# A change to a kernel

A Trainium2 kernel in raw Bass. Each change is traced through the code before it is run; then its result is given, and at the end why.

## The inputs

From the reference program:

~~~python
D_MODEL = 1024
BATCH = 1
SEQ = 512
DEPTH = 2
N_MIXERS = 2
HEAD_DIM_A = 64
DIL_GROUPS = ((128, 1), (512, 4), (2048, 16))
HEADS_PER_GROUP_A = 6
N_HEADS_A = HEADS_PER_GROUP_A * len(DIL_GROUPS)
WIDTH_A = N_HEADS_A * HEAD_DIM_A
N_BUCKETS = 32
T5_MAX_DISTANCE = 1024
N_HEADS_B = 16
QK_NOPE_DIM = 64
QK_ROPE_DIM = 32
V_HEAD_DIM = 64
Q_LORA_RANK = 256
KV_LORA_RANK = 128
WIDTH_B = N_HEADS_B * V_HEAD_DIM
IN_B = Q_LORA_RANK + KV_LORA_RANK + QK_ROPE_DIM + WIDTH_B
ROPE_THETA = 10000.0
Q_BLOCK = 128
DEPTH_A = (DEPTH + N_MIXERS - 1) // N_MIXERS
DEPTH_B = DEPTH // N_MIXERS
DEEPNORM_ALPHA = (2.0 * DEPTH) ** 0.25
DEEPNORM_BETA = (8.0 * DEPTH) ** -0.25
LN_EPS = 1e-5
RMS_EPS = 1e-6
NEG_INF = -1e30
DEPTH_2 = 4
N_MIXERS_2 = 3
N_CONV_LAYERS = (DEPTH_2 + 2) // 3
N_POOL_LAYERS = (DEPTH_2 + 1) // 3
N_ATTN_LAYERS = DEPTH_2 // 3
CONV_WIDTH = 3
POOL_WINDOWS = (2, 4, 8, 16)
N_POOL_GROUPS = len(POOL_WINDOWS)
POOL_GROUP_CH = D_MODEL // N_POOL_GROUPS
def setup_inputs(seed=0):
    out = dict(first_inputs(seed))
    for name, value in second_inputs(seed + 1).items():
        if name != "x":
            out[name + "_2"] = value
    return out
def setup_inputs(seed=0):
    import zlib
    import numpy as np
    out = dict(_drawn_inputs(seed))
    spreads = {}
    factors = {'rel_bias': 8.0,
     'ada_b': 8.0,
     'a_w_in': 3.252,
     'a_w_out': 3.664,
     'b_q_norm': 8.0,
     'b_w_uq': 6.154,
     'b_kv_norm': 8.0,
     'lambda_k1_2': 8.0}
    for name, (base, spread) in spreads.items():
        noise = np.random.default_rng([zlib.crc32(name.encode()), seed]).standard_normal(out[name].shape)
        drawn = base * np.exp(spread * noise) if base else spread * noise
        out[name] = __import__('jax').numpy.asarray(drawn.astype(out[name].dtype))
    for name, factor in factors.items():
        out[name] = (out[name] * factor).astype(out[name].dtype)
    return out
~~~

## The kernel

This version passes the check below. Parts that the changes do not touch are left out, as marked.

~~~python
import math
from contextlib import ExitStack
import numpy as np
import concourse.bass as bass
from concourse import mybir
from concourse.alu_op_type import AluOpType as ALU
ACT = mybir.ActivationFunctionType
AX = mybir.AxisListType
F32 = mybir.dt.float32
F32R = mybir.dt.float32r
P = 128
S = 512
D = 1024
KD = D // P
QB = S // P
GROUPS = ((128, 1), (512, 4), (2048, 16))
NG = len(GROUPS)
# ... lines 18 to 30 left out
DC = 128
FF = 2816
KF = FF // P
FFN_LAYERS = 4
# ... lines 35 to 39 left out
DOWN_BANKS = (4, 5, 2, 3)
C_OUT_BANKS = (0, 1, 5, 6, 2, 3, 0, 1)
LAST = HC - 1
TPC = 8
CW = TPC * P
RING = 4
# ... lines 46 to 51 left out
A_CH = 13
# ... lines 53 to 71 left out
BASE = {}
_n = 0
for _name, _k in STAGES:
    BASE[_name] = _n
    _n += _k
N_USED = _n
N_CHUNKS = -(-(N_USED + RING - 1) // RING) * RING
COLS = {}
_n = 0
for _name, _k in [("c", 8), ("ada_b", 48), ("ln_g", 16), ("ln_b", 16), ("norm_g", 128), ("conv_w", 48),
                  ("pool_scale", 8), ("q_norm", 2), ("kv_norm", 1), ("subln", 2), ("lam", 4)]:
# ... lines 83 to 88 stand in the diff
BIAS_K = 48
SPAN = 2 * 32 - 1
A_BIAS = 31 * SPAN
# ... lines 92 to 96 left out
LATE_SLOTS = 3
# ... lines 98 to 109 left out
def norm_col(layer, which, t):
    return COLS["norm_g"] + (layer * 4 + which) * KD + t
class Chain:
    def __init__(self, eng, sem):
        self.eng, self.sem, self.base, self.n = eng, sem, 0, 0
# ... lines 115 to 118 left out
    def later(self, ins):
        self.n += 1
        ins.then_inc(self.sem, 1)
    def sync(self):
        self.eng.wait_ge(self.sem, self.base + self.n)
# ... lines 124 to 135 left out
        chain.base, chain.n = start + count * per, 0
def build(nc, stream, ada_w, xT, cols, table, onehot, rope, inv_count, windows, ada_late, out):
# ... lines 138 to 145 left out
    u_hi = sb("u_hi", [P, KD, S], F32R)
    u_lo_at = place["at"]
    u_lo = sb("u_lo", [P, KD, S], F32R)
    y = sb("y", [P, KD, S], F32, at=u_lo_at)
    w_hi = sb("w_hi", [P, RING, CW], F32R)
# ... lines 151 to 154 left out
    w_raw = sb("w_raw", [P, RING, CW])
    par = sb("par", [P, N_COLS])
    mod = sb("mod", [P, 48])
    sc = sb("sc", [P, KD])
    ident = sb("ident", [P, P])
    ones = sb("ones", [P, P])
    eps_ln = sb("eps_ln", [P, 1])
    eps_rms = sb("eps_rms", [P, 1])
    col = sb("col", [P, 32])
    sqx_at = place["at"]
    sqx = sb("sqx", [P, 2, S])
    acc = sb("acc", [P, S], at=sqx_at)
    acc2 = sb("acc2", [P, S], at=sqx_at + 4 * S)
    sq = sb("sq", [P, 2, S])
# ... lines 169 to 175 left out
        at = {"n": arena + start}
# ... lines 177 to 248 left out
    ps = nc.alloc_psum_tensor("ps", [P, 8, S], F32)
# ... lines 250 to 253 left out
    def sem(name):
        return nc.alloc_semaphore(name)
    landed = [sem(f"chunk_landed{i}") for i in range(RING)]
    hi_ready = sem("chunk_hi_ready")
    lo_ready = sem("chunk_lo_ready")
    chunk_used = sem("chunk_used")
# ... lines 260 to 288 left out
    u_ready = sem("u_ready")
    acc_ready = sem("acc_ready")
    sums_done = sem("sums_done")
    dev_ready = sem("dev_ready")
    x_done = sem("x_done")
    sq_ready = sem("sq_ready")
    sq_used = sem("sq_used")
    y_last_sq = sem("last_output_squared")
    y_sums = sem("output_square_columns")
    y_factor = sem("output_factor_columns")
    y_spread = sem("output_factor_spread")
# ... lines 300 to 313 left out
    out_evac = sem("out_evac")
# ... lines 315 to 317 left out
    conv_done = sem("conv_done")
# ... lines 319 to 370 left out
    c_v_turned = sem("head_values_turned")
    c_v_out = sem("head_values_ready")
# ... lines 373 to 378 stand in the diff
        sp.dma_start(w_raw[:, slot, :], stream[c]).then_inc(landed[slot], 16)
    def split_hi(act, c0, step=0):
        slot = c0 % RING
        act.wait_ge(landed[slot], 16 * (c0 // RING + 1) + step * (16 // RING))
        if c0 >= RING:
            act.wait_ge(chunk_used, min(c0 - RING + 1, N_USED) + step)
        nc.scalar.activation(w_hi[:, slot, :], w_raw[:, slot, :], ACT.Copy).then_inc(hi_ready, 1)
    def chunk_tiles(slot, t):
        return w_hi[:, slot, t * P:(t + 1) * P], w_lo[:, slot, t * P:(t + 1) * P]
    def product(o, w, v, start, stop):
        nc.tensor.matmul(o, w[0], v[0], start=start, stop=False)
        nc.tensor.matmul(o, w[0], v[1], start=False, stop=False)
        return nc.tensor.matmul(o, w[1], v[0], start=False, stop=stop)
    def u_parts(k):
        return u_hi[:, k, :], u_lo[:, k, :]
    def m_parts(k):
        return m_hi[:, k, :], m_lo[:, k, :]
    def group(pe, o, c0, step, tiles, before=None, done=None, start=True, stop=True):
        seen = None
        for n, (c, t, parts) in enumerate(tiles):
            if c != seen:
                if t == 0:
                    pe.wait_ge(lo_ready, c0 + c + 1 + step)
                seen = c
            if before:
                before(n)
            last = n == len(tiles) - 1
            mm = product(o, chunk_tiles((c0 + c) % RING, t), parts, start and n == 0, stop and last)
            if last and done is not None:
                mm.then_inc(done, 1)
            elif last or tiles[n + 1][0] != c:
                mm.then_inc(chunk_used, 1)
# ... lines 411 to 426 left out
    def block_sums(pe, b, src, first, last):
        for r in range(QB):
            mm = pe.matmul(bank(b, P, at=r * P), src[:, r * P:(r + 1) * P], ones[:, :],
                           start=first and r == 0, stop=last and r == QB - 1)
        return mm
    def summed(b):
        return bank(b).rearrange("p (r e) -> p r e", r=QB)[:, :, 0]
    def keep_busy(pe, b, count, width):
        for _ in range(count):
            pe.matmul(bank(b, width), ones[:, :], bass.AP(ident, 0, [[P, P], [0, width // P], [1, P]]),
                      start=True, stop=True)
    def pe_factor(pe, n):
        pe.wait_ge(acc_ready, n.up("acc"))
        block_sums(pe, 7, acc, True, False)
# ... lines 441 to 446 stand in the diff
        for b in range(QB):
# ... lines 448 to 454 stand in the diff
    def dve_rs(dve, ch, n, dst):
        dve.wait_ge(dev_ready, n)
        ch(nc.vector.reciprocal(dst, dst))
    class Tally(dict):
        def up(self, name, k=1):
            self[name] = self.get(name, 0) + k
            return self[name]
    with nc.Block() as block:
# ... lines 463 to 532 left out
        def _(pool):
# ... lines 534 to 538 left out
            nc.gpsimd.affine_select(out=ident[:, :], in_=ident[:, :], compare_op=ALU.not_equal, fill=1.0,
                                    base=0, pattern=[[-1, P]], channel_multiplier=1).then_inc(consts_made, 1)
            def four(i):
                for s in range(RING):
                    pool.wait_ge(hi_ready, i * RING + s + 1)
                    for half in (slice(0, CW // 2), slice(CW // 2, CW)):
                        ins = nc.gpsimd.tensor_tensor(w_lo[:, s, half], w_raw[:, s, half], w_hi[:, s, half].bitcast(F32),
# ... lines 546 to 549 left out
        def _(pe):
# ... lines 551 to 570 left out
            def layernorm_sums(layer):
                pe.wait_ge(acc_ready, n.up("acc"))
# ... lines 573 to 576 left out
                pe.wait_ge(out_evac, KD * (layer + 1))
                block_sums(pe, 7, x[:, KD - 1, :], False, True).then_inc(ln_sum, 1)
                pe.wait_ge(ln_sq_ready, KD * (layer + 1))
                block_sums(pe, 6, sq[:, 1, :], False, True).then_inc(ln_sq_summed, 1)
                pe.wait_ge(ln_d, layer + 1)
                spread_column(4, 4)
# ... lines 583 to 592 stand in the diff
                            pe.wait_ge(lo_ready, c0 + j + 1)
                        product(bank(j), chunk_tiles((c0 + j) % RING, k), u_parts(k), k == 0, False)
                for j in range(4):
                    for k in range(KD - late, KD):
                        if j == 0:
                            pe.wait_ge(u_ready, n["u"] - KD + k + 1)
                        mm = product(bank(j), chunk_tiles((c0 + j) % RING, k), u_parts(k), False, k == KD - 1)
                    mm.then_inc(chunk_used, 1)
                    if j == 2 and squares:
                        pe_sums(pe, n.up("acc"), acc[:, :])
# ... lines 603 to 914 left out
            for j in range(2 * QB):
                b, half = j // 2, j % 2
                if j >= 4:
                    pe.wait_ge(v_ready, V0 + j - 3)
                slot, w = BASE["b_v"] % RING, slice(half * S, (half + 1) * S)
# ... lines 920 to 925 left out
            for i in range(NB_BLOCKS):
                p, step = i // 8, i % 8
# ... lines 928 to 934 left out
                if p + 1 < NPAIR:
                    if step == 0:
                        b_queries(p + 1, 0)
                    if step == 4:
                        b_queries(p + 1, 1)
                if p and step == 6:
# ... lines 941 to 947 stand in the diff
                        if k == order[0]:
                            pe.wait_ge(lo_ready, base + m + 1)
                        mm = product(bank(m), chunk_tiles((base + m) % RING, k), m_parts(k), k == order[0], k == order[-1])
                        if k == order[-1]:
                            mm.then_inc(chunk_used, 1)
# ... lines 953 to 965 stand in the diff
                              [(0, k, u_parts(k)) for k in range(KD)])
                column(2, 4, 0)
                pe.wait_ge(h_done, layer * KF + 1)
                column(3, 0, 0)
                def up(it):
                    for f in range(2):
                        pe.wait_ge(h_done, layer * KF + (2 if f == 0 and is_first(it) else 3 + f) + 2 * it)
                        column(4 + f, 2 - 2 * f, 4 * it)
# ... lines 974 to 991 left out
                def last_group():
                    pe.wait_ge(out_evac, OUT_BEFORE_FFN[layer] + KD - 4)
                    c0 = BASE[f"down{layer}"] + 3 * (KD - 1)
# ... lines 995 to 1013 left out
                def down(it):
                    first = is_first(it)
                    for j in range(4):
                        if layer == FFN_LAYERS - 1 and it == 1 and j == 3:
                            last_group()
                            return
                        if not first:
                            pe.wait_ge(out_evac, OUT_BEFORE_FFN[layer] + 4 * it + j - 3)
# ... lines 1022 to 1036 stand in the diff
                        if not (first and c < 2):
                            pe.wait_ge(conv_read, which * KD + 4 * it + c - 1)
                        for j in range(3):
                            if first and 3 * c + j < 4:
                                continue
                            group(pe, bank(3 * (c % 2) + j), BASE[f"conv_in{which}"] + 3 * c + j, it * 12,
# ... lines 1043 to 1050 stand in the diff
                slot, w0 = (BASE["pool"] + g // 2) % RING, g % 2 * S
                at = slice(b * P, (b + 1) * P)
                for k in range(2):
                    w = slice(w0 + 2 * P * k, w0 + 2 * P * (k + 1))
                    mm = product(bank(POOL_Z_BANKS[4 * (g // 2) + b], 2 * P, at=2 * P * (g % 2)),
                                 (u_hi[:, 2 * g + k, at], u_lo[:, 2 * g + k, at]),
# ... lines 1057 to 1059 left out
            for k in range(KD):
                pe.wait_ge(u_ready, n["u"] - KD + k + 1)
# ... lines 1062 to 1096 left out
                if m >= 2:
                    pool_sum(m - 2)
            pool_sum(KD - 2)
# ... lines 1100 to 1106 stand in the diff
                    pe.wait_ge(c_sq, 2 * hd + e + 1)
                    mm = block_sums(pe, 7, sq[:, e, :], e == 0, e == 1)
                mm.then_inc(c_sums, 1)
# ... lines 1110 to 1175 left out
                    mm = product(bank(C_OUT_BANKS[m]), chunk_tiles((BASE["c_out"] + m) % RING, k), m_parts(k),
                                 k == 0, k == KD - 1)
# ... lines 1178 to 1235 left out
            for m in range(4, KD):
                if m >= 6:
                    pe.wait_ge(out_evac, OUT_BEFORE_C + m - 5)
# ... lines 1239 to 1246 stand in the diff
        @block.scalar
        def _(act):
            n = Tally()
            act.dma_start(par[:, :], cols).then_inc(const_landed, 16)
            act.dma_start(tab[0:HOT_ROWS, :], table).then_inc(tab_landed, 16)
            act.wait_ge(const_landed, 16)
            nc.scalar.activation(sc[:, :], par[:, COLS["c"]:COLS["c"] + KD], ACT.Silu).then_inc(c_silu, 1)
            split_hi(act, 0)
            begun = set()
# ... lines 1256 to 1261 left out
            def ada_parts():
                for t in range(KD):
# ... lines 1264 to 1266 left out
                    for dst in (u_hi[:, t, :], tmp[:, t % 2, :]):
                        nc.scalar.activation(dst, x[:, t, :], ACT.Identity, scale=mod[:, 32 + t:33 + t],
                                             bias=mod[:, 24 + t:25 + t]).then_inc(u_hi_ready, 1)
# ... lines 1270 to 1425 left out
            def layernorm_parts(layer, stage, next_ada, next_scaled):
# ... lines 1427 to 1431 left out
                nc.scalar.activation(col[:, 12:12 + QB], col[:, 12:12 + QB], ACT.Sqrt,
                                     bias=eps_ln[:, 0:1]).then_inc(dev_ready, 1)
                if next_ada:
                    ada_parts()
                if next_scaled is not None:
                    scaled_parts(*next_scaled)
            def x_square_to_add(t):
                if t >= 5:
                    act.wait_ge(sq_used, n.get("squ", 0) + t - 3)
                nc.scalar.activation(x_square_tile(t) if t else acc[:, :], x[:, t, :], ACT.Square).then_inc(sq_ready, 1)
                if t == KD - 1:
# ... lines 1443 to 1453 stand in the diff
                    else:
                        x_square(t)
                    if windows_at is not None and t >= windows_at:
                        g = t - windows_at
                        act.wait_ge(win_landed, 16)
                        nc.scalar.activation(win[:, g, :], win_raw[:, g, :], ACT.Copy).then_inc(win_ready, 1)
# ... lines 1460 to 1499 left out
            for j in range(2 * QB):
                b, half = j // 2, j % 2
# ... lines 1502 to 1508 left out
            for i in range(NB_BLOCKS):
                p, step = i // 8, i % 8
# ... lines 1511 to 1532 left out
            def out_squares(stage):
                for m in range(KD):
# ... lines 1535 to 1541 stand in the diff
                nc.scalar.activation(sq[:, 1, :], bank(b), ACT.Square).then_inc(y_last_sq, 1)
            def out_square(m):
                act.wait_ge(out_evac, n["out"] + m + 1)
                square_slot()
                nc.scalar.activation(sq[:, m % 2, :], y[:, m, :], ACT.Square).then_inc(sq_ready, 1)
            n["out"] = 2 * KD
            def finish(nxt, stage):
                n.up("out", KD)
                if nxt is not None:
                    begin(stage)
                act.wait_ge(y_sums, n.up("last"))
                nc.scalar.activation(col[:, 12:12 + QB], summed(7), ACT.Sqrt, bias=eps_rms[:, 0:1],
                                     scale=1.0 / D).then_inc(dev_ready, 1)
                if stage == "pool":
                    act.dma_start(win_raw[:, :, :], windows).then_inc(win_landed, 16)
                    act.dma_start(inv[:, :, :], inv_count).then_inc(inv_landed, 16)
                if nxt is not None:
                    scaled_parts(*nxt, windows_at=4 if stage == "pool" else None)
            def ffn(layer, nxt, stage=None):
                def up(it):
                    first = is_first(it)
                    for f in range(2):
                        if not first:
                            chunk(f"up{layer}", 2 * f, 4 * it)
                        elif f == 0:
                            for c in range(3):
                                chunk(f"up{layer}", c, 0)
                            dev_of_added(rs_x, eps_rms)
                            chunk(f"up{layer}", 3, 0)
                        act.wait_ge(g_scaled, layer * KF + 2 * it + f + 1)
                        nc.scalar.activation(tmp[:, f, :], tmp[:, f, :], ACT.Silu).then_inc(g_silu, 1)
# ... lines 1573 to 1586 stand in the diff
                        halves = nxt is None and m == KD - 1
                        for c in range(3):
# ... lines 1589 to 1595 stand in the diff
                down(0)
# ... lines 1597 to 1605 stand in the diff
                def in_body(it):
                    first = is_first(it)
                    for c in range(4):
                        for j in range(3):
                            chunk(f"conv_in{which}", 3 * c + j, 12 * it)
                            if first and c == 0 and j == 2:
# ... lines 1612 to 1618 stand in the diff
            nc.scalar.activation(col[:, 24:24 + QB], summed(7), ACT.Sqrt, bias=eps_rms[:, 0:1],
                                 scale=1.0 / D).then_inc(dev_ready, 1)
            act.wait_ge(pool_rs, 1)
            for q in range(2 * QB):
# ... lines 1623 to 1626 left out
                nc.scalar.activation(m_hi[:, q, :], bank(POOL_Z_BANKS[q]), ACT.Copy,
                                     scale=col[:, 24 + q % QB:25 + q % QB]).then_inc(z_hi_ready, 1)
            chunk("pool", 1)
            for m in range(KD):
                out_square(m)
            n.up("out", KD)
            begin("up1")
# ... lines 1634 to 1640 stand in the diff
            chunk("c_in", 1)
            chunk("c_in", 2)
            dev_of_added(rs_x, eps_rms)
            chunk("c_in", 3)
            chunk("c_in", 4)
# ... lines 1646 to 1660 left out
            def c_norm(hd):
# ... lines 1662 to 1665 left out
                nc.scalar.activation(col[:, 12:12 + QB], summed(7), ACT.Sqrt, bias=eps_rms[:, 0:1],
                                     scale=1.0 / (2 * DC)).then_inc(dev_ready, 1)
            for hd in range(HC):
# ... lines 1669 to 1688 left out
                if hd < LAST:
                    for j in range(8, 11):
                        chunk("c_in", 6 * hd + j)
                c_turned(hd, 3)
            c_norm(LAST)
            for m in range(KD):
                if m:
# ... lines 1696 to 1703 stand in the diff
            for c in range(N_USED + RING - 1, N_CHUNKS):
                split_hi(act, c)
        @block.vector
        def _(dve):
# ... lines 1708 to 1758 left out
            def late_rows(c):
# ... lines 1760 to 1766 left out
                else:
                    ins = nc.vector.scalar_tensor_tensor(out=a, in0=late_ring[:, slot, :], scalar=sc[:, k:k + 1], in1=a,
# ... lines 1769 to 1928 left out
            def layernorm(layer, nxt_scaled):
# ... lines 1930 to 1943 left out
                for t in range(KD):
                    g0, b0 = COLS["ln_g"] + 8 * layer + t, COLS["ln_b"] + 8 * layer + t
# ... lines 1946 to 1958 left out
                if nxt_scaled is None:
                    first_lo(KD - 1)
                    n.up("u", KD)
                    dve.wait_ge(u_ready, n["u"])
                next_parts(nxt_scaled, KD)
            def add_square(dst, t, last):
                dve.wait_ge(sq_ready, n.up("sq"))
                nc.vector.tensor_tensor(dst[:, :], dst[:, :], sq[:, t % 2, :], ALU.add).then_inc(sq_used, 1)
# ... lines 1967 to 1978 stand in the diff
                dve.wait_ge(sq_ready, n.up("sq", 2 if t == 1 else 1))
                nc.vector.tensor_tensor(acc[:, :], acc[:, :], x_square_tile(t),
                                        ALU.add).then_inc(sq_used, 2 if t == 1 else 1)
# ... lines 1982 to 1993 stand in the diff
                    add_x_square(2)
                elif added and t == KD:
                    for k in range(3, KD):
                        add_x_square(k)
# ... lines 1998 to 2008 left out
            c0 = BASE["b_lat"]
# ... lines 2010 to 2056 left out
            def b_key_lo(p, hh):
                dve.wait_ge(k_hi_ready, 2 * p + hh + 1)
                r = slice(64 * hh, 64 * hh + 64)
                ins = nc.vector.tensor_tensor(kb_lo[r, p % 2, hh, :], ps[r, 7, :], kb_hi[r, p % 2, hh, :].bitcast(F32),
# ... lines 2061 to 2093 left out
            for i in range(NB_BLOCKS):
                p, step = i // 8, i % 8
# ... lines 2096 to 2132 left out
            def finish(layer, which, nxt):
                f = n.up("fin")
                c = col[:, 12:12 + QB]
                dve.wait_ge(dev_ready, n.up("dev"))
                nc.vector.reciprocal(c, c).then_inc(y_factor, 1)
                dve.wait_ge(y_spread, f)
                factor = bank(6)
                def scaled_y(t):
                    g0 = norm_col(layer, which, t)
                    ch.later(nc.vector.scalar_tensor_tensor(out=tmp[:, 2 + t % 2, :], in0=y[:, t, :],
                                                            scalar=par[:, g0:g0 + 1], in1=factor, op0=ALU.mult,
                                                            op1=ALU.mult))
                scaled_y(0)
                for t in range(KD):
                    ch.sync()
                    nc.vector.tensor_tensor(x[:, t, :], x[:, t, :], tmp[:, 2 + t % 2, :], ALU.add).then_inc(x_done, 1)
# ... lines 2149 to 2154 stand in the diff
                n.up("out")
                if m < KD - 1:
                    nc.vector.tensor_copy(y[:, m, :], bank(b)).then_inc(out_evac, 1)
                    add_square(acc, m, m == KD - 2)
                else:
# ... lines 2160 to 2166 stand in the diff
                    dve.wait_ge(chunk_used, c1 + 1)
                    nc.vector.tensor_tensor(tmp[:, f, :], bank(at), rs_x[:, :], ALU.mult).then_inc(g_scaled, 1)
                    dve.wait_ge(chunk_used, c1 + 2)
                    ch(nc.vector.tensor_tensor(tmp[:, 2 + f, :], bank(at + 1), rs_x[:, :], ALU.mult))
                    dve.wait_ge(g_silu, layer * KF + fi + 1 + step)
# ... lines 2172 to 2175 left out
                def up(it):
                    for f in range(2):
                        column(4 + f, 2 - 2 * f, f, 2 * it)
                rounds(dve, (KF - 4) // 2, up, ch)
                ch(nc.vector.memset(acc[:, :], 0.0))
                def finish_half(half):
# ... lines 2182 to 2187 left out
                    factor = bank(6 - half, 2 * P, at=2 * P * half)
                    def scaled_y(t):
                        g0 = norm_col(layer, 3, t)
                        ch.later(nc.vector.scalar_tensor_tensor(out=tmp[:, 2 + t % 2, w], in0=y[:, t, w],
                                                                scalar=par[:, g0:g0 + 1], in1=factor, op0=ALU.mult,
                                                                op1=ALU.mult))
                    scaled_y(0)
                    for t in range(KD):
                        ch.sync()
                        ins = nc.vector.tensor_tensor(x[:, t, w], x[:, t, w], tmp[:, 2 + t % 2, w], ALU.add)
                        if half:
                            ins.then_inc(x_done, 1)
                        else:
                            ch.later(ins)
                        if t + 1 < KD:
                            scaled_y(t + 1)
                def down(it):
                    for j in range(4):
                        m = 4 * it + j
                        if layer == FFN_LAYERS - 1 and m == KD - 1:
# ... lines 2208 to 2220 stand in the diff
                        ci = 4 * it + c
                        c1 = BASE[f"conv_in{which}"] + 3 * ci
                        for j in range(3):
                            dve.wait_ge(chunk_used, c1 + j + 1)
                            ins = nc.vector.tensor_tensor(cv[:, j, :], bank(3 * (c % 2) + j), rs_x[:, :], ALU.mult)
# ... lines 2226 to 2233 left out
                        ch(nc.vector.scalar_tensor_tensor(out=cv[:, 2, 0:S - 1], in0=cv[:, 1, 1:S],
                                                          scalar=par[:, bass.ds(w0 + 16, 1)], in1=cv[:, 2, 0:S - 1],
                                                          op0=ALU.mult, op1=ALU.add))
                        ch(nc.vector.tensor_tensor(cv[:, 2, :], cv[:, 2, :], cv[:, 0, :], ALU.mult))
                        ch(nc.vector.tensor_copy(m_hi[:, ci, :], cv[:, 2, :]))
                        nc.vector.tensor_tensor(m_lo[:, ci, :], cv[:, 2, :], m_hi[:, ci, :].bitcast(F32),
# ... lines 2240 to 2250 stand in the diff
            dve.wait_ge(pool_rs, 1)
            for q in range(2 * QB):
                dve.wait_ge(z_hi_ready, q + 1)
                nc.vector.scalar_tensor_tensor(out=m_lo[:, q, :], in0=bank(POOL_Z_BANKS[q]),
                                               scalar=col[:, 24 + q % QB:25 + q % QB], in1=m_hi[:, q, :].bitcast(F32),
                                               op0=ALU.mult, op1=ALU.subtract).then_inc(pool_in, 1)
            dve.wait_ge(inv_landed, 16)
            for m in range(KD):
                dve.wait_ge(pool_out, m + 1)
                p0 = COLS["pool_scale"] + m
                nc.vector.scalar_tensor_tensor(out=y[:, m, :], in0=bank(POOL_BANKS[m]), scalar=par[:, p0:p0 + 1],
# ... lines 2262 to 2269 stand in the diff
                unit = 6 * hd + j
                b = unit if hd == 0 else unit % 2
                dve.wait_ge(chunk_used, BASE["c_in"] + unit + 1)
# ... lines 2273 to 2277 left out
                ins = nc.vector.tensor_tensor(qc_lo[:, hd % 2, j, :], tmp[:, j, :],
                                              qc_hi[:, hd % 2, j, :].bitcast(F32), ALU.subtract)
                ins.then_inc(q_evac, 1) if j else ch(ins)
            def c_keys(hd, j):
# ... lines 2282 to 2288 left out
                ins = nc.vector.tensor_tensor(kc_lo[:, hd % 2, j, :], tmp[:, 2 + j, :],
# ... lines 2290 to 2324 left out
            def c_outputs(hd):
                ch.sync()
                dve.wait_ge(c_spread, hd + 1)
                for e in range(2):
# ... lines 2329 to 2331 left out
                    ins = nc.vector.tensor_tensor(m_lo[:, k, :], tmp[:, e, :], m_hi[:, k, :].bitcast(F32),
# ... lines 2333 to 2371 left out
                    c_keys(hd + 1, 1)
            c_gained(LAST)
# ... lines 2374 to 2385 stand in the diff
R0 = 2 * UNITS * NJ
Q0 = K0 = VE0 = G0 = 9
# ... lines 2388 to 2505 left out
    def ffn(i):
        wg, wu, wd = (a[f"ffn_w_{n}_2"][i] for n in ("gate", "up", "down"))
        for f in range(KF):
            chunks.append(_pack(_by_columns(wg, [f]) + _by_columns(wu, [f])))
        for m in range(KD):
            chunks.append(_pack(_by_columns(wd, [m])))
    def conv(j):
        w = a["conv_w_in_2"][j]
        for c in range(KD):
            chunks.append(_pack(_by_columns(w, [c, KD + c, 2 * KD + c])))
        chunks.append(_pack(_by_columns(a["conv_w_out_2"][j], range(KD))))
# ... lines 2517 to 2532 left out
    late = np.concatenate([w[i, :, :, j].reshape(KD, P, D) for i, j in ((0, 2), (1, 0), (1, 1), (1, 2))])
    col = lambda v: np.asarray(v).reshape(-1, P)
# ... lines 2535 to 2555 left out
~~~

## The check

Each version is built for the chip and then run in the instruction-level simulator with its race detector on. The run must end, and the outputs must be finite and agree with the reference within bounds. A version can fail by a data race, a semaphore race, a deadlock, NaN or inf, wrong values, a read of memory that it has not written, or a refusal by the build. The simulator fills memory that was never written with NaN and refuses most reads of bytes that still belong to an earlier tile. The race detector takes semaphore waits and drains, with what follows from them, as order. Queue order serves between TensorE's matmuls and transposes, except in the row-tile case below; on another engine it does not order a compute instruction's write after an earlier compute instruction's read, whatever the distance. It also counts as data races, when nothing orders them, two engines on one PSUM bank and 32-partition quadrant, reads included; two matmuls from different row tiles of one tiling mode into one bank and quadrant; and two Pool instructions in which different Q7 cores both read or both write the same 16 partitions, the cores being counted from each operand's start partition. A wait on an engine's compute instruction covers its earlier compute instructions. Most reads of SBUF or PSUM bytes last written under another tensor's name are refused, padding included.

## Change 1, to the kernel above

~~~diff
--- before.py
+++ after.py
@@ -83,6 +83,9 @@
     COLS[_name] = _n
     _n += _k
 N_COLS = _n
+FIRST, SECOND = slice(0, S // 2), slice(S // 2, S)
+HALVES = (FIRST, SECOND)
+SUM_BANKS = (7, 5)
 NB = HA + HC
 BIAS_W = 1024
 TOE = S + (QB - 1) * P
@@ -373,6 +376,9 @@
     rsx_made = sem("rs_x_ready")
     out_stored = sem("out_stored")
     half_done = sem("last_output_first_half_done")
+    x_half = sem("first_half_tile_of_x_done")
+    u_hi_half = sem("first_half_tile_hi_ready")
+    u_half = sem("first_half_tile_ready")
     def bank(b, n=S, p0=0, p1=P, at=0):
         return ps[p0:p1, b, at:at + n]
     def load_chunk(sp, c, slot):
@@ -441,6 +447,21 @@
         pe.wait_ge(y_last_sq, n.up("last"))
         block_sums(pe, 7, sq[:, 1, :], False, True).then_inc(y_sums, 1)
         pe_spread(pe, n)
+    def pe_factor_halves(pe, n):
+        for half in range(2):
+            pe.wait_ge(y_last_sq, n.up("last"))
+            for r in (2 * half, 2 * half + 1):
+                mm = pe.matmul(bank(SUM_BANKS[half], P, at=r * P), sq[:, 1, r * P:(r + 1) * P], ones[:, :],
+                               start=False, stop=r == 2 * half + 1)
+            mm.then_inc(y_sums, 1)
+        keep_busy(pe, 6, 1, 2 * P)
+        for half in range(2):
+            pe.wait_ge(y_factor, n.up("fin"))
+            for b in (2 * half, 2 * half + 1):
+                mm = pe.matmul(bank(6 + half, P, at=b % 2 * P), bass.AP(col, 12 + b, [[32, P], [0, P]]), ident[:, :],
+                               start=True, stop=True)
+            mm.then_inc(y_spread, 1)
+        keep_busy(pe, 0, 4, 2 * P)
     def pe_spread(pe, n):
         keep_busy(pe, 5, 2, 2 * P)
         pe.wait_ge(y_factor, n.up("fin"))
@@ -448,7 +469,7 @@
             r = bass.AP(col, 12 + b, [[32, P], [0, P]])
             mm = pe.matmul(bank(6, P, at=b * P), r, ident[:, :], start=True, stop=True)
         mm.then_inc(y_spread, 1)
-        keep_busy(pe, 5, 6, 2 * P)
+        keep_busy(pe, 7, 6, 2 * P)
     def act_dev(act, n, dst, width, eps, b=7):
         act.wait_ge(sums_done, n)
         nc.scalar.activation(dst, bank(b), ACT.Sqrt, bias=eps[:, 0:1], scale=1.0 / width).then_inc(dev_ready, 1)
@@ -583,10 +604,31 @@
                 pe.wait_ge(ln_factor, layer + 1)
                 spread_column(5, 12)
                 keep_busy(pe, 3, 5, 2 * P)
-            def opening(c0, squares):
+            def sums_at(step):
+                def before(k):
+                    if k == step:
+                        pe.wait_ge(acc_ready, n.up("acc"))
+                        for r in range(QB):
+                            pe.matmul(bank(SUM_BANKS[r // 2], P, at=r * P), acc[:, r * P:(r + 1) * P], ones[:, :],
+                                      start=r % 2 == 0, stop=False)
+                return before
+            def first_tile_halves(c0):
+                for half, w in enumerate(HALVES):
+                    if half:
+                        pe.wait_ge(u_ready, n["u"] - KD + 1)
+                    else:
+                        pe.wait_ge(u_half, n.up("uh"))
+                    for j in range(4):
+                        if half == 0:
+                            pe.wait_ge(lo_ready, c0 + j + 1)
+                        product(bank(j, 2 * P, at=2 * P * half), chunk_tiles((c0 + j) % RING, 0),
+                                (u_hi[:, 0, w], u_lo[:, 0, w]), half == 0, False)
+            def opening(c0, squares, halves=False):
                 n.up("u", KD)
                 late = 2
-                for k in range(KD - late):
+                if halves:
+                    first_tile_halves(c0)
+                for k in range(1 if halves else 0, KD - late):
                     pe.wait_ge(u_ready, n["u"] - KD + k + 1)
                     for j in range(4):
                         if k == 0:
@@ -941,7 +983,7 @@
                     b_spread(p - 1)
             b_spread(NPAIR - 1)
             b_pv(NB_BLOCKS - 2)
-            def out8(base, count0, tile_ready, order=tuple(range(KD)), after_third=None):
+            def out8(base, count0, tile_ready, order=tuple(range(KD)), after_third=None, in_last=None):
                 for k in order:
                     tile_ready(k)
                     for m in range(2):
@@ -953,13 +995,14 @@
                 for m in range(2, KD):
                     if m >= 4:
                         pe.wait_ge(out_evac, count0 + m - 3)
-                    group(pe, bank(m % 4), base + m, 0, [(0, k, m_parts(k)) for k in range(KD)])
+                    group(pe, bank(m % 4), base + m, 0, [(0, k, m_parts(k)) for k in range(KD)],
+                          before=in_last if m == KD - 1 else None)
                     if m == 2 and after_third:
                         after_third()
             out8(BASE["b_out"], KD, lambda k: pe.wait_ge(m_split, KA + k + 1), after_third=layernorm_first)
             layernorm_sums(1)
             def ffn(layer):
-                opening(BASE[f"up{layer}"], True)
+                opening(BASE[f"up{layer}"], True, True)
                 def column(f, at, step):
                     for j in range(2):
                         group(pe, bank(at + j), BASE[f"up{layer}"] + 2 * f + j, step,
@@ -1022,15 +1065,18 @@
                         h_last = lambda k: pe.wait_ge(h_done, layer * KF + max(k + 1, KF - 2))
                         group(pe, bank(DOWN_BANKS[j]), BASE[f"down{layer}"] + 3 * j, it * 12,
                               [(k // TPC, k % TPC, (h_hi[:, k, :], h_lo[:, k, :])) for k in range(KF)],
-                              before=h_last if first and j == 0 else None)
-                if layer == FFN_LAYERS - 1:
+                              before=h_last if first and j == 0 else
+                              sums_at(16) if layer in (1, 2) and it == 1 and j == 3 else None)
+                if layer:
                     down(0)
                     down(1)
+                    if layer < FFN_LAYERS - 1:
+                        pe_factor_halves(pe, n)
                 else:
                     rounds(pe, 2, down)
                     pe_factor(pe, n)
             def conv(which):
-                opening(BASE[f"conv_in{which}"], True)
+                opening(BASE[f"conv_in{which}"], True, which == 1)
                 def in_body(it):
                     first = is_first(it)
                     for c in range(4):
@@ -1043,8 +1089,8 @@
                                   [(0, k, u_parts(k)) for k in range(KD)])
                 rounds(pe, 2, in_body)
                 out8(BASE[f"conv_out{which}"], OUT_BEFORE_CONV[which],
-                     lambda k: pe.wait_ge(conv_done, which * KD + max(k + 1, KD - 1)))
-                pe_factor(pe, n)
+                     lambda k: pe.wait_ge(conv_done, which * KD + max(k + 1, KD - 1)), in_last=sums_at(6))
+                pe_factor_halves(pe, n)
             conv(0)
             ffn(0)
             def pool_project(g, b):
@@ -1100,7 +1146,7 @@
             pool_sum(KD - 1)
             pe_spread(pe, n)
             ffn(1)
-            opening(BASE["c_in"], True)
+            opening(BASE["c_in"], True, True)
             C_V_BANKS = (4, 7)
             def head_sums(hd):
                 for e in range(2):
@@ -1239,8 +1285,9 @@
                 if m == 4:
                     group_high_first(pe, bank(C_OUT_BANKS[m]), BASE["c_out"] + m, m_parts)
                 else:
-                    group(pe, bank(C_OUT_BANKS[m]), BASE["c_out"] + m, 0, [(0, k, m_parts(k)) for k in range(KD)])
-            pe_factor(pe, n)
+                    group(pe, bank(C_OUT_BANKS[m]), BASE["c_out"] + m, 0, [(0, k, m_parts(k)) for k in range(KD)],
+                          before=sums_at(6) if m == KD - 1 else None)
+            pe_factor_halves(pe, n)
             ffn(2)
             conv(1)
             ffn(3)
@@ -1443,11 +1490,17 @@
                     n.up("squ", KD)
             def dev_of_added(dst, eps):
                 act_dev(act, n.up("sums"), dst[:, :], D, eps)
-            def scaled_parts(layer, which, windows_at=None):
+            def scaled_parts(layer, which, windows_at=None, halves=False):
                 for t in range(KD):
+                    g0 = norm_col(layer, which, t)
+                    w = slice(0, S)
+                    if halves and t == 0:
+                        w = SECOND
+                        act.wait_ge(x_half, n.up("xh"))
+                        nc.scalar.activation(u_hi[:, t, FIRST], x[:, t, FIRST], ACT.Copy,
+                                             scale=par[:, g0:g0 + 1]).then_inc(u_hi_half, 1)
                     act.wait_ge(x_done, n.up("xd"))
-                    g0 = norm_col(layer, which, t)
-                    nc.scalar.activation(u_hi[:, t, :], x[:, t, :], ACT.Copy,
+                    nc.scalar.activation(u_hi[:, t, w], x[:, t, w], ACT.Copy,
                                          scale=par[:, g0:g0 + 1]).then_inc(u_hi_ready, 1)
                     if windows_at is None:
                         x_square_to_add(t)
@@ -1535,7 +1588,25 @@
                     chunk(stage, m)
                     if m < KD - 1:
                         out_square(m)
-                last_square(BASE[stage] + KD, (KD - 1) % 4)
+                half_squares(BASE[stage] + KD, (KD - 1) % 4)
+            def half_squares(used, b):
+                act.wait_ge(chunk_used, used)
+                act.wait_ge(sq_used, n["squ"] - 1)
+                for w in HALVES:
+                    nc.scalar.activation(sq[:, 1, w], ps[:, b, w], ACT.Square).then_inc(y_last_sq, 1)
+            def half_root(half, b=None):
+                act.wait_ge(y_sums, n.up("last"))
+                c = 2 * half
+                nc.scalar.activation(col[:, 12 + c:14 + c], summed(SUM_BANKS[half] if b is None else b)[:, c:c + 2], ACT.Sqrt, bias=eps_rms[:, 0:1],
+                                     scale=1.0 / D).then_inc(dev_ready, 1)
+            def finish_halves(nxt, stage, b):
+                n.up("out", KD)
+                half_root(0)
+                half_root(1)
+                nc.scalar.activation(y[:, KD - 1, :], bank(b), ACT.Copy).then_inc(out_evac, 1)
+                begun.add(stage)
+                scaled_parts(*nxt, halves=True)
+                act.wait_ge(hi_ready, BASE[stage] + RING)
             def last_square(used, b):
                 act.wait_ge(chunk_used, used)
                 act.wait_ge(sq_used, n["squ"] - 1)
@@ -1573,14 +1644,10 @@
                         if not first:
                             chunk(f"up{layer}", 2 * f + 1, 4 * it)
                 rounds(act, KF // 2, up)
-                def half_root(half, b):
+                def last_half(half, b):
                     act.wait_ge(sq_used, n["squ"] - 1)
-                    nc.scalar.activation(sq[:, 1, 2 * P * half:2 * P * (half + 1)], bank(b, 2 * P),
-                                         ACT.Square).then_inc(y_last_sq, 1)
-                    act.wait_ge(y_sums, n.up("last"))
-                    c = 2 * half
-                    nc.scalar.activation(col[:, 12 + c:14 + c], summed(7)[:, c:c + 2], ACT.Sqrt, bias=eps_rms[:, 0:1],
-                                         scale=1.0 / D).then_inc(dev_ready, 1)
+                    nc.scalar.activation(sq[:, 1, HALVES[half]], bank(b, 2 * P), ACT.Square).then_inc(y_last_sq, 1)
+                    half_root(half, 7)
                 def down(it):
                     for j in range(4):
                         m = 4 * it + j
@@ -1589,7 +1656,7 @@
                             if halves and c == 1:
                                 root_table()
                                 act.wait_ge(half_done, 1)
-                                half_root(0, DOWN_BANKS[3])
+                                last_half(0, DOWN_BANKS[3])
                             chunk(f"down{layer}", 3 * j + c, 12 * it)
                         if m < KD - 1:
                             out_square(m)
@@ -1597,9 +1664,13 @@
                 down(1)
                 if nxt is None:
                     act.wait_ge(chunk_used, BASE[f"down{layer}"] + 3 * KD)
-                    half_root(1, 0)
+                    last_half(1, 0)
                     return
                 root_table()
+                if layer:
+                    half_squares(BASE[f"down{layer}"] + 3 * KD, DOWN_BANKS[3])
+                    finish_halves(nxt, stage, DOWN_BANKS[3])
+                    return
                 last_square(BASE[f"down{layer}"] + 3 * KD, DOWN_BANKS[3])
                 finish(nxt, stage)
             def conv(which, nxt, stage):
@@ -1612,7 +1683,7 @@
                                 dev_of_added(rs_x, eps_rms)
                 rounds(act, 2, in_body)
                 out_squares(f"conv_out{which}")
-                finish(nxt, stage)
+                finish_halves(nxt, stage, (KD - 1) % 4)
             conv(0, (0, 2), "up0")
             ffn(0, (1, 0), "pool")
             act.wait_ge(sqx_summed, SQX_WITH_POOL)
@@ -1634,7 +1705,7 @@
             act.wait_ge(sq_used, n["squ"])
             nc.scalar.activation(col[:, 12:12 + QB], summed(7), ACT.Sqrt, bias=eps_rms[:, 0:1],
                                  scale=1.0 / D).then_inc(dev_ready, 1)
-            scaled_parts(1, 2)
+            scaled_parts(1, 2, halves=True)
             ffn(1, (2, 0), "c_in")
             act.wait_ge(c_rows, 16 * HC)
             load_band(band_c[:, 0, :], 0)
@@ -1696,8 +1767,8 @@
                     chunk("c_out", m)
                 if m < KD - 1:
                     out_square(m)
-            last_square(BASE["c_out"] + KD, C_OUT_BANKS[KD - 1])
-            finish((2, 2), "up2")
+            half_squares(BASE["c_out"] + KD, C_OUT_BANKS[KD - 1])
+            finish_halves((2, 2), "up2", C_OUT_BANKS[KD - 1])
             ffn(2, (3, 0), "conv_in1")
             conv(1, (3, 2), "up3")
             ffn(3, None)
@@ -1967,12 +2038,18 @@
                 dve.wait_ge(sq_used, n["sq"])
                 if last:
                     nc.vector.tensor_copy(col[:, 31:32], dst[:, 0:1]).then_inc(acc_ready, 1)
-            def scaled_tile(layer, which, t):
+            def scaled_tile(layer, which, t, w=slice(0, S)):
                 dve.wait_ge(u_hi_ready, n.up("u_hi"))
                 g0 = norm_col(layer, which, t)
-                nc.vector.scalar_tensor_tensor(out=u_lo[:, t, :], in0=x[:, t, :], scalar=par[:, g0:g0 + 1],
-                                               in1=u_hi[:, t, :].bitcast(F32), op0=ALU.mult,
+                nc.vector.scalar_tensor_tensor(out=u_lo[:, t, w], in0=x[:, t, w], scalar=par[:, g0:g0 + 1],
+                                               in1=u_hi[:, t, w].bitcast(F32), op0=ALU.mult,
                                                op1=ALU.subtract).then_inc(u_ready, 1)
+            def first_half_tile(layer, which):
+                dve.wait_ge(u_hi_half, n.up("u_hi_half"))
+                g0 = norm_col(layer, which, 0)
+                nc.vector.scalar_tensor_tensor(out=u_lo[:, 0, FIRST], in0=x[:, 0, FIRST], scalar=par[:, g0:g0 + 1],
+                                               in1=u_hi[:, 0, FIRST].bitcast(F32), op0=ALU.mult,
+                                               op1=ALU.subtract).then_inc(u_half, 1)
             def add_x_square(t):
                 if t > 1:
                     dve.wait_ge(sq_used, n["sq"])
@@ -1982,12 +2059,12 @@
                 if t == KD - 1:
                     dve.wait_ge(sq_used, n["sq"])
                     nc.vector.tensor_copy(col[:, 31:32], acc[:, 0:1]).then_inc(acc_ready, 1)
-            def next_parts(nxt, t):
+            def next_parts(nxt, t, w=slice(0, S)):
                 if nxt is None:
                     return
                 layer, which, added = nxt
                 if t >= 1:
-                    scaled_tile(layer, which, t - 1)
+                    scaled_tile(layer, which, t - 1, w)
                 if added and t == 4:
                     add_x_square(1)
                 elif added and t == 6:
@@ -2149,6 +2226,43 @@
                     if t + 1 < KD:
                         scaled_y(t + 1)
                     next_parts(nxt, t + 1)
+            def last_output(stage, used):
+                c = BASE[stage] + RING - 1
+                slot = c % RING
+                dve.wait_ge(landed[slot], 16 * (c // RING + 1))
+                dve.wait_ge(chunk_used, used)
+                dve.wait_ge(hi_ready, c)
+                nc.vector.tensor_copy(w_hi[:, slot, :], w_raw[:, slot, :]).then_inc(hi_ready, 1)
+                n.up("out")
+                n.up("last", 2)
+            def finish_halves(layer, which, nxt, factor_halves=True):
+                for half in range(2 if factor_halves else 1):
+                    c = col[:, 12 + 2 * half:14 + 2 * half] if factor_halves else col[:, 12:12 + QB]
+                    dve.wait_ge(dev_ready, n.up("dev"))
+                    nc.vector.reciprocal(c, c).then_inc(y_factor, 1)
+                factor = ps[:, 6:8, 0:S // 2] if factor_halves else ps[:, 6, :].rearrange("p (h e) -> p h e", h=2)
+                def scaled_y(t, h=slice(0, 2)):
+                    g0 = norm_col(layer, which, t)
+                    ch.later(nc.vector.scalar_tensor_tensor(out=ps[:, 4 + t % 2, :].rearrange("p (h e) -> p h e", h=2)[:, h],
+                                                            in0=y[:, t, :].rearrange("p (h e) -> p h e", h=2)[:, h],
+                                                            scalar=par[:, g0:g0 + 1], in1=factor[:, h], op0=ALU.mult,
+                                                            op1=ALU.mult))
+                def add_y(t, done, w=slice(0, S)):
+                    ch.sync()
+                    nc.vector.tensor_tensor(x[:, t, w], x[:, t, w], ps[:, 4 + t % 2, w], ALU.add).then_inc(done, 1)
+                dve.wait_ge(y_spread, n.up("fin"))
+                scaled_y(0, slice(0, 1))
+                add_y(0, x_half, FIRST)
+                if factor_halves:
+                    dve.wait_ge(y_spread, n.up("fin"))
+                scaled_y(0, slice(1, 2))
+                dve.wait_ge(out_evac, n["out"])
+                first_half_tile(nxt[0], nxt[1])
+                for t in range(KD):
+                    add_y(t, x_done, slice(0, S) if t else SECOND)
+                    if t + 1 < KD:
+                        scaled_y(t + 1)
+                    next_parts(nxt, t + 1, slice(0, S) if t else SECOND)
             def rs_of_x():
                 dve_rs(dve, ch, n.up("dev"), rs_x[:, :])
             def evac_y(m, b):
@@ -2160,7 +2274,7 @@
                     dve.wait_ge(y_last_sq, n.up("last"))
                     nc.vector.tensor_copy(y[:, m, :], bank(b)).then_inc(out_evac, 1)
                     dve.wait_ge(out_evac, n["out"])
-            def ffn(layer, nxt):
+            def ffn(layer, nxt, stage=None):
                 rs_of_x()
                 def column(fi, at, f, step):
                     c1 = BASE[f"up{layer}"] + 2 * fi + 2 * step
@@ -2208,13 +2322,18 @@
                             finish_half(0)
                             finish_half(1)
                             return
+                        if layer in (1, 2) and m == KD - 1:
+                            last_output(stage, BASE[f"down{layer}"] + 3 * KD)
+                            return
                         dve.wait_ge(chunk_used, BASE[f"down{layer}"] + 3 * m + 3)
                         evac_y(m, DOWN_BANKS[j])
                 down(0)
                 down(1)
-                if layer < FFN_LAYERS - 1:
+                if layer == 0:
                     finish(layer, 3, nxt)
-            def conv(which, layer, nxt):
+                elif layer < FFN_LAYERS - 1:
+                    finish_halves(layer, 3, nxt)
+            def conv(which, layer, nxt, stage):
                 rs_of_x()
                 def in_body(it):
                     for c in range(4):
@@ -2240,11 +2359,12 @@
                                                 ALU.subtract).then_inc(conv_done, 1)
                 rounds(dve, 2, in_body, ch)
                 ch(nc.vector.memset(acc[:, :], 0.0))
-                for m in range(KD):
+                for m in range(KD - 1):
                     dve.wait_ge(chunk_used, BASE[f"conv_out{which}"] + m + 1)
                     evac_y(m, m % 4)
-                finish(layer, 1, nxt)
-            conv(0, 0, (0, 2, True))
+                last_output(stage, BASE[f"conv_out{which}"] + KD)
+                finish_halves(layer, 1, nxt)
+            conv(0, 0, (0, 2, True), "up0")
             ffn(0, (1, 0, False))
             dve.wait_ge(dev_ready, n.up("dev"))
             nc.vector.reciprocal(col[:, 24:24 + QB], col[:, 24:24 + QB]).then_inc(pool_rs, 1)
@@ -2262,8 +2382,8 @@
                                                in1=inv[:, m // 2, :], op0=ALU.mult, op1=ALU.mult).then_inc(out_evac, 1)
             n.up("out", KD)
             n.up("sq", KD)
-            finish(1, 1, (1, 2, True))
-            ffn(1, (2, 0, True))
+            finish_halves(1, 1, (1, 2, True), False)
+            ffn(1, (2, 0, True), "c_in")
             rs_of_x()
             nc.vector.memset(col[:, 29:30], 0.0).then_inc(rsx_made, 1)
             def c_queries(hd, j):
@@ -2374,12 +2494,13 @@
             c_factors(LAST)
             c_outputs(LAST)
             ch(nc.vector.memset(acc[:, :], 0.0))
-            for m in range(KD):
+            for m in range(KD - 1):
                 dve.wait_ge(chunk_used, BASE["c_out"] + m + 1)
                 evac_y(m, C_OUT_BANKS[m])
-            finish(2, 1, (2, 2, True))
-            ffn(2, (3, 0, True))
-            conv(1, 3, (3, 2, True))
+            last_output("up2", BASE["c_out"] + KD)
+            finish_halves(2, 1, (2, 2, True))
+            ffn(2, (3, 0, True), "conv_in1")
+            conv(1, 3, (3, 2, True), "up3")
             ffn(3, None)
 T0 = M0 = UNITS * NJ
 O0 = QB * NJ
~~~

### Trace

1. The diff, hunk by hunk.
   - Constants `FIRST`, `SECOND`, `HALVES`, `SUM_BANKS = (7, 5)`.
   - Three semaphores: `x_half`, `u_hi_half`, `u_half`.
   - PE: new `pe_factor_halves` (banks 7, 5, 6, 7, 0). `pe_spread`'s last `keep_busy` moves from bank 5 to 7.
   - PE: `sums_at`, `first_tile_halves`, and `opening` with `halves`.
   - PE: `out8(in_last)`. `ffn` opens in halves, and `down` is unrolled with `sums_at(16)` for layers 1 and 2. `conv`, `c_in` and `c_out` follow.
   - ACT: `scaled_parts(halves)`, `half_squares`, `half_root`, `finish_halves` (copies the last `y` tile, adds to `out_evac`), and `last_half`.
   - DVE: `scaled_tile`/`next_parts` with a width, `first_half_tile`, `last_output` (writes `w_hi`, adds to `hi_ready`), and `finish_halves` (banks 4, 5 as scratch, 6, 7 as factor). The callers pass a `stage`.

2. Do the half sums accumulate rightly? `start=r % 2 == 0` sets the flag at r=0 (bank 7) and r=2 (bank 5). r=1 and r=3 find their bits clear and overwrite, because the Trainium skill's PSUM page says a flagged matmul clears the bits of the whole bank. `pe_factor_halves` then adds with `start=False`. Between the two nothing writes bank 5 or 7: the last group is in bank 3 (conv, down) or 1 (`C_OUT_BANKS[7]`). ACT reads columns r=0,1 of bank 7 and r=2,3 of bank 5 through `[:, c:c + 2]`, which matches.

3. Is bank 5 free when the sums start? Its last data are `c_out` m=2, down m=5, or a conv input product. DVE evacuates all of these before the `acc_ready` that follows m=6, and `sums_at` waits for it. Could that wait deadlock inside the last group? `acc_ready` needs group 6's `chunk_used`, DVE's copy and ACT's `out_square(6)`. ACT issues that before half 7, and its preceding splits need only earlier groups. No cycle.

4. The split-opening arithmetic. For j=0..3, half 0 runs `start=True` at columns 0–255, clearing the bank's bits. Half 1 runs `start=False` at 256–511, so its first matmul overwrites and the next two add. k=1..7 have `start=False`. `lo_ready` is waited for in half 0, the `k == 0` place it had before.

5. Callers against producers. Half openings: ffn 0, 1, 2, 3, conv 1, `c_in`, six in all. DVE's `finish_halves`: conv 0, pool, ffn 1, `c_out`, ffn 2, conv 1, six. ACT with `halves=True`: the same six. `u_half`, `x_half` and `u_hi_half` therefore match. Tile 0's second half gives the one `u_hi_ready` and one `u_ready`, keeping 8 per stage.

6. Tallies. A halved finish gives two each of `y_last_sq`, `y_sums`, `dev_ready`, `y_factor` and `y_spread`. PE counts `last` and `fin` twice. ACT's `half_root` counts `last` twice. DVE counts `dev` twice, `fin` twice, and `n.up("last", 2)`. The pool case has `factor_halves` False: one `dev`, one `fin`, against `pe_spread`'s single increment.

7. `hi_ready` now has two incrementers. In `last_output`, c = BASE[stage]+3. DVE waits `hi_ready >= c`, reached when ACT has done the last `chunk` of the old stage: for conv, BASE+7+3 is its index, so the count is BASE[next]+3. DVE's increment gives BASE[next]+4, and ACT waits exactly `BASE[stage] + RING` before another split. The increments are serial. The body of `chunk`/`begin` is left out; `split_hi` and the closing loop from `N_USED + RING - 1` fit a lead of 3.

8. Is the `w_hi` slot free? Its old chunk is BASE[stage]-1, and the wait `chunk_used >= used`, the end of the old stage, covers PE. Pool's reads precede `lo_ready`, which PE waited for. `landed` covers the raw data. The F32R destination is filled by a DVE copy as `m_hi` already is.

9. `out_evac` with an ACT increment: DVE gives seven, then ACT adds the eighth after `y_sums`, which follows `acc_ready`. DVE waits for `n["out"]` before its next ones. PE's mid-stage waits end at count0+4, so no wait can be met by a different increment.

10. `y` lies on `u_lo`. Does `first_half_tile` overwrite an unread `y[:, 0, FIRST]`? Its read is `scaled_y(0, slice(0, 1))`, and `add_y` runs `ch.sync()` before. The second-half read touches other bytes and is synced by the next `add_y`. At t=1, tile 1's `u_lo` is written after that tile's sync. At t=7, `y[:, 7]` was read by `scaled_y(7)` and synced before `next_parts(nxt, 8)`. ACT's write of `y[:, 7]` follows `chunk_used` for PE's old reads, and `scaled_y(7)` follows the `out_evac` wait.

11. Scratch banks 4 and 5, reused on DVE: `scaled_y(2)` writes bank 4 after `add_y(0)` read it. Before it, `scaled_tile(0)` waits `u_hi_ready`, which ACT gives after `x_done`. That closes the write after read, and `scaled_y(3)` is closed the same way through tile 1. Each instruction has one PSUM tensor input: `factor` or the scratch, beside `y` or `x` in SBUF. Both write fp32.

12. Bank conflicts in the finish.
    - DVE reads bank 6 while PE writes bank 7: different banks. DVE touches bank 7 only after the second `y_spread`.
    - ACT's read of bank 7 precedes `dev_ready`, DVE's reciprocal and `y_factor`, which PE waits for.
    - ACT's bank 5 read precedes the second `dev_ready`, taken before any `scaled_y`.
    - `keep_busy` on bank 0 meets nobody: the ACT copy reads bank 3 or 1.
    - Openings write bank 3 or 1 only after `u_half`, which follows DVE's `out_evac` wait.
    - In `pe_spread`, `keep_busy(pe, 7, ...)` follows `y_factor`, so after ACT's root read. It also leaves bank 5 to DVE in the pool finish.

13. Do PE's later writes catch DVE still reading the factor? `pe_sums` into bank 7 waits for `acc_ready`, which `add_x_square(7)` gives after `scaled_y(7)`. `column(2, 4, 0)` into bank 4 follows the opening, which waits for the last `u_ready`, after `add_y(7)`. conv's first banks 4 and 5 follow likewise.

14. Shared SBUF bytes: `half_squares` fills `sq[:, 1, w]` after `sq_used`, and PE reads each half after its own `y_last_sq`. `col[:, 14:16]` is written while `col[:, 12:14]` is used: disjoint. ACT's next square into `acc` follows both `y_sums`, hence PE's `acc` reads.

15. Layer 3 keeps its path: `last_half` calls `half_root(half, 7)`, the same bank and columns as before, and `last_output` is limited to layers 1 and 2. `last_group`'s body is left out.

16. Weighing. The riskiest new access is DVE's first-half `u_lo` write over `y`, closed by `ch.sync()` in `add_y`. Next is DVE's `w_hi` write, closed by `chunk_used` and ACT's `hi_ready` wait. No fault was found; the residue is in omitted lines. The forecast is a pass.

Verdict before the run: it passes the check (chance of passing: 82 in 100).

### Result

The version passed the check. It also gave the right result on a Trainium2 chip.

## Why change 1 passed

A near version failed with a data race:

~~~text
PsumBankConflict: PSUM bank conflict (core 0): DVE READ(ps) and the earlier Activation READ(ps) both use PSUM bank 3, partitions 0-31, and nothing orders them: the earlier instruction is Activation instruction #521 and engine DVE is only synchronized with Activation instructions through #519.
Prior Instruction I-13433 : ACT Activation out=[dt.float32@sq_67_set+768:[[1024, 128], [1, 256]]] in=[dt.float32@ps_set+1792:[[4096, 128], [1, 256]], 0, 1, 0] func=ActivationFunctionType.Square  update:S[last_output_squared]++1
Current Instruction I-16280 : DVE TensorCopy out=[dt.float32@y_51_set+3584:[[4096, 128], [1, 512]]] in=[dt.float32@ps_set+1536:[[4096, 128], [1, 512]]]  update:S[out_evac]++1
~~~

From that version to this one (the hunks that bear on the fault; 6 others are left out):

~~~diff
--- before.py
+++ after.py
@@ -1592,13 +1595,14 @@
                 for w in HALVES:
                     nc.scalar.activation(sq[:, 1, w], ps[:, b, w], ACT.Square).then_inc(y_last_sq, 1)
-            def half_root(half):
+            def half_root(half, b=None):
                 act.wait_ge(y_sums, n.up("last"))
                 c = 2 * half
-                nc.scalar.activation(col[:, 12 + c:14 + c], summed(7)[:, c:c + 2], ACT.Sqrt, bias=eps_rms[:, 0:1],
+                nc.scalar.activation(col[:, 12 + c:14 + c], summed(SUM_BANKS[half] if b is None else b)[:, c:c + 2], ACT.Sqrt, bias=eps_rms[:, 0:1],
                                      scale=1.0 / D).then_inc(dev_ready, 1)
-            def finish_halves(nxt, stage):
+            def finish_halves(nxt, stage, b):
                 n.up("out", KD)
                 half_root(0)
                 half_root(1)
+                nc.scalar.activation(y[:, KD - 1, :], bank(b), ACT.Copy).then_inc(out_evac, 1)
                 begun.add(stage)
                 scaled_parts(*nxt, halves=True)
@@ -1666,5 +1670,5 @@
                 if layer:
                     half_squares(BASE[f"down{layer}"] + 3 * KD, DOWN_BANKS[3])
-                    finish_halves(nxt, stage)
+                    finish_halves(nxt, stage, DOWN_BANKS[3])
                     return
                 last_square(BASE[f"down{layer}"] + 3 * KD, DOWN_BANKS[3])
@@ -1680,5 +1684,5 @@
                 rounds(act, 2, in_body)
                 out_squares(f"conv_out{which}")
-                finish_halves(nxt, stage)
+                finish_halves(nxt, stage, (KD - 1) % 4)
             conv(0, (0, 2), "up0")
             ffn(0, (1, 0), "pool")
@@ -1765,5 +1769,5 @@
                     out_square(m)
             half_squares(BASE["c_out"] + KD, C_OUT_BANKS[KD - 1])
-            finish_halves((2, 2), "up2")
+            finish_halves((2, 2), "up2", C_OUT_BANKS[KD - 1])
             ffn(2, (3, 0), "conv_in1")
             conv(1, (3, 2), "up3")
@@ -2223,5 +2227,5 @@
                         scaled_y(t + 1)
                     next_parts(nxt, t + 1)
-            def last_output(stage, used, b):
+            def last_output(stage, used):
                 c = BASE[stage] + RING - 1
                 slot = c % RING
@@ -2230,6 +2234,5 @@
                 dve.wait_ge(hi_ready, c)
                 nc.vector.tensor_copy(w_hi[:, slot, :], w_raw[:, slot, :]).then_inc(hi_ready, 1)
-                nc.vector.tensor_copy(y[:, KD - 1, :], bank(b)).then_inc(out_evac, 1)
-                dve.wait_ge(out_evac, n.up("out"))
+                n.up("out")
                 n.up("last", 2)
             def finish_halves(layer, which, nxt, factor_halves=True):
@@ -2247,9 +2252,10 @@
                     nc.vector.tensor_tensor(x[:, t, w], x[:, t, w], ps[:, 4 + t % 2, w], ALU.add).then_inc(done, 1)
                 dve.wait_ge(y_spread, n.up("fin"))
-                scaled_y(0, FIRST)
+                scaled_y(0, slice(0, 1))
                 add_y(0, x_half, FIRST)
                 if factor_halves:
                     dve.wait_ge(y_spread, n.up("fin"))
-                scaled_y(0, SECOND)
+                scaled_y(0, slice(1, 2))
+                dve.wait_ge(out_evac, n["out"])
                 first_half_tile(nxt[0], nxt[1])
                 for t in range(KD):
@@ -2318,5 +2324,5 @@
                             return
                         if layer in (1, 2) and m == KD - 1:
-                            last_output(stage, BASE[f"down{layer}"] + 3 * KD, DOWN_BANKS[j])
+                            last_output(stage, BASE[f"down{layer}"] + 3 * KD)
                             return
                         dve.wait_ge(chunk_used, BASE[f"down{layer}"] + 3 * m + 3)
@@ -2357,5 +2363,5 @@
                     dve.wait_ge(chunk_used, BASE[f"conv_out{which}"] + m + 1)
                     evac_y(m, m % 4)
-                last_output(stage, BASE[f"conv_out{which}"] + KD, (KD - 1) % 4)
+                last_output(stage, BASE[f"conv_out{which}"] + KD)
                 finish_halves(layer, 1, nxt)
             conv(0, 0, (0, 2, True), "up0")
@@ -2492,5 +2498,5 @@
                 dve.wait_ge(chunk_used, BASE["c_out"] + m + 1)
                 evac_y(m, C_OUT_BANKS[m])
-            last_output("up2", BASE["c_out"] + KD, C_OUT_BANKS[KD - 1])
+            last_output("up2", BASE["c_out"] + KD)
             finish_halves(2, 1, (2, 2, True))
             ffn(2, (3, 0, True), "conv_in1")
~~~

The weak point is the last output tile, because two readers take it from one PSUM bank: ACT's two half squares, `nc.scalar.activation(sq[:, 1, w], ps[:, b, w], ACT.Square)`, and the copy into `y[:, KD - 1, :]`. In the near version DVE did the copy inside `last_output`, right after its `hi_ready` increment, with no wait on `y_last_sq`.

The message names that pair. ACT #521 is a Square reading `ps` from +1792, the second half of bank 3, which starts at +1536. The DVE TensorCopy reads all 512 columns from +1536. DVE was ordered only through ACT #519, likely by `dve.wait_ge(hi_ready, c)`. The check's stated rule decides it: two engines on one bank and quadrant conflict, reads included. The Trainium skill's PSUM page says this also collides on silicon; no chip run of the near version is shown.

This version moves the copy to ACT: `nc.scalar.activation(y[:, KD - 1, :], bank(b), ACT.Copy).then_inc(out_evac, 1)`, after both squares and both `half_root` calls. DVE no longer reads that bank here. `dve.wait_ge(out_evac, n["out"])` stands before the scaling of tile 7. It also precedes `first_half_tile`, whose `u_half` lets PE reopen the banks.

The older `evac_y` also copies on DVE, but there `dve.wait_ge(y_last_sq, n.up("last"))` comes first.

The trace in hindsight. The forecast was right. Steps 9 and 12 decided it: the eighth `out_evac` comes from ACT, the ACT copy reads bank 3 or 1, and openings follow DVE's `out_evac` wait. Neither step asked whether the copy could meet the half squares on the same bank; the fact that both now sit on ACT closes that. Step 16 instead ranked the `u_lo` write over `y` as riskiest.

Step 15 is false in "`last_output` is limited to layers 1 and 2". That guard stands only inside `ffn`; `conv` calls it for both of its runs (layers 0 and 3), and so does the `c_out` path.

Step 7 leaned on the left-out bodies of `chunk` and `begin`, as it said. The pass settles its count of `hi_ready` in the simulator, and the chip run gave the right result.

To carry over. When a change splits or moves the evacuation of a PSUM bank, list every engine that reads that bank, reads against reads included, and find the wait between them or confirm that both readers are on one engine.
